# A change to a kernel

A Trainium2 kernel in raw Bass. Each change is traced through the code before it is run; then its result is given, and at the end why.

## The inputs

From the reference program:

~~~python
D_MODEL = 2048
BATCH = 1
SEQ = 256
DEPTH = 1
DN_HEADS = 16
DN_DK = 128
DN_DV = 128
DN_CONV = 4
DN_CHUNK = 64
DN_QK = DN_HEADS * DN_DK
DN_V = DN_HEADS * DN_DV
DA_HEADS = 16
DA_HEAD_DIM = 64
DA_V_DIM = 2 * DA_HEAD_DIM
DA_QK = DA_HEADS * 2 * DA_HEAD_DIM
DA_V = DA_HEADS * DA_V_DIM
Q_BLOCK = 128
D_FF = -(-8 * D_MODEL // (3 * 256)) * 256
DEEPNORM_ALPHA = (2 * DEPTH) ** 0.25
DEEPNORM_BETA = (8 * DEPTH) ** -0.25
LN_EPS = 1e-5
RMS_EPS = 1e-6
IN_SIZES = (DN_QK, DN_QK, DN_V, DN_V, DN_HEADS, DN_HEADS, DA_QK, DA_QK, DA_V, D_MODEL, D_MODEL)
D_IN = sum(IN_SIZES)
kernel_name = 'hybrid_gdn_diffattn_alibi_deepnorm'
_drawn_inputs = setup_inputs
def setup_inputs(seed: int = 0) -> dict:
    key = jax.random.key(seed)
    ks = jax.random.split(key, 16)
    f32 = jnp.float32
    bounds = _partition_bounds()
    def dense(k, shape, fan_in, gain=1.0):
        return jax.random.normal(k, shape, f32) * (gain * fan_in ** -0.5)
    col_scale = np.ones((D_IN,), np.float32)
    col_scale[bounds[2]:bounds[3]] = DEEPNORM_BETA
    col_scale[bounds[8]:bounds[9]] = DEEPNORM_BETA
    x = jax.random.normal(ks[0], (BATCH, SEQ, D_MODEL), f32)
    w_in = dense(ks[1], (DEPTH, D_MODEL, D_IN), D_MODEL) * jnp.asarray(col_scale)
    conv_w = dense(ks[2], (DEPTH, DN_CONV, 2 * DN_QK + DN_V), DN_CONV)
    a_log = jnp.log(jax.random.uniform(ks[3], (DEPTH, DN_HEADS), f32, 1.0, 16.0))
    dt = jnp.exp(jax.random.uniform(ks[4], (DEPTH, DN_HEADS), f32, math.log(1e-3), math.log(1e-1)))
    dt_bias = dt + jnp.log(-jnp.expm1(-dt))
    dn_norm_w = 1.0 + 0.02 * jax.random.normal(ks[5], (DEPTH, DN_DV), f32)
    da_lambda = 0.1 * jax.random.normal(ks[6], (DEPTH, 4, DA_HEAD_DIM), f32)
    da_norm_w = 1.0 + 0.02 * jax.random.normal(ks[7], (DEPTH, DA_V_DIM), f32)
    w_branch_a = dense(ks[8], (DEPTH, DN_V, D_MODEL), DN_V, DEEPNORM_BETA)
    w_branch_b = dense(ks[9], (DEPTH, DA_V, D_MODEL), DA_V, DEEPNORM_BETA)
    w_out = dense(ks[10], (DEPTH, D_MODEL, D_MODEL), D_MODEL, DEEPNORM_BETA)
    ln_g = 1.0 + 0.02 * jax.random.normal(ks[11], (DEPTH, 2, D_MODEL), f32)
    ln_b = 0.02 * jax.random.normal(ks[12], (DEPTH, 2, D_MODEL), f32)
    w_gate = dense(ks[13], (DEPTH, D_MODEL, D_FF), D_MODEL, DEEPNORM_BETA)
    w_up = dense(ks[14], (DEPTH, D_MODEL, D_FF), D_MODEL, DEEPNORM_BETA)
    w_down = dense(ks[15], (DEPTH, D_FF, D_MODEL), D_FF, DEEPNORM_BETA)
    return {'x': x, 'w_in': w_in, 'conv_w': conv_w, 'a_log': a_log, 'dt_bias': dt_bias,
            'dn_norm_w': dn_norm_w, 'da_lambda': da_lambda, 'da_norm_w': da_norm_w,
            'w_branch_a': w_branch_a, 'w_branch_b': w_branch_b, 'w_out': w_out,
            'ln_g': ln_g, 'ln_b': ln_b, 'w_gate': w_gate, 'w_up': w_up, 'w_down': w_down}
def setup_inputs(seed=0):
    import zlib
    import numpy as np
    out = dict(_drawn_inputs(seed))
    spreads = {}
    factors = {'a_log': 3.048, 'dn_norm_w': 8.0, 'da_lambda': 3.354, 'da_norm_w': 8.0}
    for name, (base, spread) in spreads.items():
        noise = np.random.default_rng([zlib.crc32(name.encode()), seed]).standard_normal(out[name].shape)
        drawn = base * np.exp(spread * noise) if base else spread * noise
        out[name] = __import__('jax').numpy.asarray(drawn.astype(out[name].dtype))
    for name, factor in factors.items():
        out[name] = (out[name] * factor).astype(out[name].dtype)
    return out
~~~

## The kernel

This version passes the check below. Parts that the changes do not touch are left out, as marked.

~~~python
import math
from contextlib import ExitStack
import numpy as np
import concourse.bass as bass
from concourse import mybir
F32 = mybir.dt.float32
I32 = mybir.dt.int32
F32R = mybir.dt.float32r
ALU = mybir.AluOpType
ACT = mybir.ActivationFunctionType
X = mybir.AxisListType.X
P = 128
D = 2048
SEQ = 256
TOK = SEQ // P
KC = D // P
HEADS = 16
HB = 4
NB = HEADS // HB
CH = 64
CONV = 4
D_FF = -(-8 * D // (3 * 256)) * 256
NG = 512
TK = 2
CONV_SLOTS = [(9, 12), (17, 20), (27, 30)]
DA_TURN = [(21, 23), (27, 29)]
DA_TURN_FIRST = [(10, 12), (18, 20)]
HEAD_SLOTS = [0, 6, 12, 18]
CK_SLOTS = [18, 20, 23, 25]
CONV_LINKS, DN_LINKS, DA_LINKS = 12, 54, 69
TPG = KC // TK
RING = 4
AHEAD = 3
ALPHA = 2.0 ** 0.25
LAMBDA_INIT = 0.8 - 0.6 * math.exp(0.0)
LN_EPS = 1e-5
RMS_EPS = 1e-6
FG = D_FF // NG
PIECES = [(0, 4), (4, 8), (8, FG)]
BODY = 4 * TPG
N_DN, N_DA = 0, NB * BODY
N_GB = N_DA + NB * BODY
N_BR = N_GB + BODY
N_OUT = N_BR + 2 * BODY
N_FFN = N_OUT + BODY
N_TILES = N_FFN + 2 * TPG * FG + 4 * (D_FF // P // TK)
LEVELS = 6
CONST = {}
# ... lines 49 to 53 left out
NCONST = _at
PARAM = {}
# ... lines 56 to 59 left out
NPARAM = _at
SC = {"beta": (0, 8), "g": (8, 16), "eg": (16, 24), "tail": (24, 32), "total": (32, 48)}
NSC = 48
def build(nc, xT, xrow, weights, w_ab, consts, early, params, lam_in, ln_in, out):
    ctx = ExitStack()
    def sb(name, shape, dt=F32):
        return ctx.enter_context(nc.sbuf_tensor(name, shape, dt))
    def sem(name):
        return ctx.enter_context(nc.semaphore(name))
    with ctx:
        act_x = sb("act_x", [P, 2, KC, SEQ], F32R)
        act_a = sb("act_a", [P, 2, KC, SEQ], F32R)
        dn = ExitStack()
        def tmp(name, shape):
            return dn.enter_context(nc.sbuf_tensor(name, shape, F32))
# ... lines 75 to 82 left out
        AT = tmp("AT", [P, 8, CH])
        QKT = tmp("QKT", [P, 8, CH])
        T = tmp("T", [P, 8, CH])
        TT = tmp("TT", [P, 8, CH])
# ... lines 87 to 89 left out
        S = tmp("S", [P, HB, P])
# ... lines 91 to 96 left out
        lnp = gates[:, 1]
# ... lines 98 to 118 left out
        pg = [[ctx.enter_context(nc.psum_tensor(f"pg{a}{t}", [P, NG], F32)) for t in range(TOK)] for a in range(2)]
        B = [ctx.enter_context(nc.psum_tensor(f"B{i}", [P, NG], F32)) for i in range(4)]
        def c(name):
            a, b = CONST[name]
            return cst[:, a:b]
        def s_(name):
            a, b = SC[name]
            return cur[:, a:b]
# ... lines 127 to 130 left out
        def bc(ap, n):
            return ap.unsqueeze(2).broadcast_to([P, ap.shape[1], n])
        def rep(ap, m):
            return ap.unsqueeze(1).broadcast_to([P, m, ap.shape[1]])
        xt4 = [cT[:, 0], cT[:, 1], cT[:, 2],
               kn[:, :, :, :].rearrange("p t h d -> p (t h d)").rearrange("p (h s) -> p h s", h=HB)]
        xres = [b[:, :, :].rearrange("p h s -> p (h s)").rearrange("p (t n) -> p t n", t=TOK) for b in (qT, kT)]
# ... lines 138 to 148 left out
        ln_full = sem("ln_full")
        xres_full = [sem("xres_full0"), sem("xres_full1")]
        xres_used = sem("xres_used")
# ... lines 152 to 162 left out
        N = {n: sem(n) for n in once + counted}
        class Chain:
            def __init__(self, eng, sm_, base=0):
                self.eng, self.sem, self.base, self.n = eng, sm_, base, 0
            def __call__(self, ins):
                self.n += 1
                ins.then_inc(self.sem, 1)
                self.eng.wait_ge(self.sem, self.base + self.n)
        def hi(buf, k, n, t0=0, t1=SEQ):
            return buf[:, 0, bass.ds(k, n), t0:t1]
        def lo(buf, k, n, t0=0, t1=SEQ):
            return buf[:, 1, bass.ds(k, n), t0:t1]
        def ffn_walk(eng, up, down):
            n, g, cnt = N_FFN, 4 * NB + 2 + NB + 2, NB
            up(n, g, cnt, None)
            with eng.Fori(1, 4) as f:
                up(n + 2 * TPG * f, g + f, cnt + f, (act_x, 4 * (f - 1)))
            up(n + 2 * TPG * 4, g + 4, cnt + 4, (act_x, 12))
            n, g, cnt = n + 2 * TPG * 5, g + 5, cnt + 5
            down(0, n, g, TPG, act_x, cnt, (act_b, 0))
            n, g = n + 4 * TPG, g + 2
            up(n, g, cnt, None)
            with eng.Fori(1, 3) as f:
                up(n + 2 * TPG * f, g + f, cnt + f, (act_b, 4 * f))
            up(n + 2 * TPG * 3, g + 3, cnt + 3, (act_b, 12))
            n, g, cnt = n + 2 * TPG * 4, g + 4, cnt + 4
            down(1, n, g, TPG, act_b, cnt, (act_x, 0))
            n, g = n + 4 * TPG, g + 2
            up(n, g, cnt, None)
            up(n + 2 * TPG, g + 1, cnt + 1, (act_x, 4))
            n, g, cnt = n + 4 * TPG, g + 2, cnt + 2
            down(2, n, g, 2 * (FG - 8), act_x, cnt, (act_x, 8))
        block = ctx.enter_context(nc.Block())
        @block.sync
        def _(sp):
            for i in range(4):
                sp.dma_start(xt4[i], xT[i]).then_inc(xt_full[i], 16)
                sp.dma_start(raw[:, i].rearrange("p k n -> p (k n)"), weights[i]).then_inc(raw_full[i], 16)
            sp.dma_start(w_sq[:, 0:NG], w_ab).then_inc(const_full, 16)
            sp.dma_start(cst[:, :], consts).then_inc(const_full, 16)
            sp.dma_start(par[:, :], params).then_inc(const_full, 16)
            sp.dma_start(u_sq[:, 0, 0:3, :].rearrange("p a b -> p (a b)"), early).then_inc(const_full, 16)
            sp.dma_start(vda[:, 0, 0:4 * CH], lam_in).then_inc(const_full, 16)
            total = weights.shape[0]
            for n in counted:
                sp.sem_inc(N[n], 1)
            def later(m):
                for r in range(RING):
                    sp.wait_ge(hi_done, RING * m + r - RING + 1)
                    sp.wait_ge(lo_done, RING * m + r - RING + 1)
                    sp.dma_start(raw[:, r].rearrange("p k n -> p (k n)"),
                                 weights[bass.ds(RING * m + r, 1)].rearrange("o p n -> (o p) n")
                                 ).then_inc(raw_full[r], 16)
            out_m = N_OUT // RING
            with sp.Fori(1, out_m) as m:
                later(m)
            sp.wait_ge(N["dve_oT2"], 1 + HEADS)
            for g in range(2):
                sp.dma_start(xres[g], xrow[g]).then_inc(xres_full[g], 16)
            at = out_m
            for g in range(2, 4):
                with sp.Fori(at, out_m + 2 * g - 1) as m:
                    later(m)
                at = out_m + 2 * g - 1
                sp.wait_ge(xres_used, g - 1)
                sp.dma_start(xres[g % 2], xrow[g]).then_inc(xres_full[g % 2], 16)
            sp.wait_ge(N["dve_m"], 1 + NB)
            sp.dma_start(lnp, ln_in[0]).then_inc(ln_full, 16)
            with sp.Fori(at, total // RING) as m:
                later(m)
            sp.wait_ge(N["dve_x1"], 8)
            sp.dma_start(lnp, ln_in[1]).then_inc(ln_full, 16)
            for i in range(8):
                cq, t = divmod(i, TOK)
                sp.wait_ge(N["dve_x1"], 8 + i + 1)
                sp.dma_start(out[0, t * P:(t + 1) * P, cq * NG:(cq + 1) * NG], y[:, t, cq * NG:(cq + 1) * NG]
                             ).then_inc(out_full, 16)
            sp.wait_ge(out_full, 16 * 8)
        @block.tensor
        def _(pe):
            def mm(o, l, r, start=True, stop=True):
                return nc.tensor.matmul(o, l, r, start=start, stop=stop)
            def gemm_tile(n, q, a, k0, pair, last):
                r = q % RING
                pe.wait_ge(hi_done, n + 1)
                pe.wait_ge(lo_done, n + 1)
                for k in range(TK):
                    for t in range(TOK):
                        xh = a[:, 0, k0 + k, t * P:(t + 1) * P]
# ... lines 252 to 254 left out
                        mm(pg[pair][t][:, :], xh, wlo[:, r, k, :], False, False)
                        end = mm(pg[pair][t][:, :], xl, whi[:, r, k, :], False, last and k == TK - 1)
                end.then_inc(tile_used, 1)
            def prologue(s):
# ... lines 259 to 271 left out
            def x_ready(s):
                if s < TPG and s % 2 == 0:
                    pe.wait_ge(x_hi, s // 2 + 1)
                    pe.wait_ge(x_lo, s // 2 + 1)
            def turn_conv(j, kind, half):
                pe.wait_ge(evac[[0, 1, 0][kind]], 2 * j + [1, 1, 2][kind])
                pe.wait_ge(N["dve_conv"], 1 + 6 * j + 2 * kind + half)
                if kind == half == 0 and not isinstance(j, int):
                    pe.wait_ge(N["dve_oT"], j)
                for i in range(2):
                    for t in range(TOK):
                        h = 2 * half + i
                        last = nc.tensor.transpose(B[0][:, i * SEQ + t * P:i * SEQ + (t + 1) * P],
                                                   hraw[:, t, h * P:(h + 1) * P], ident)
                last.then_inc(N["pe_conv"], 1)
            def dn_conv(j, s):
                for kind, slots in enumerate(CONV_SLOTS):
                    if s in slots:
                        turn_conv(j, kind, slots.index(s))
            def waits_end():
                pe.sem_inc(N["pe_passed"], 1)
# ... lines 293 to 427 left out
            def da_turn(j, which, half, e, first):
                pe.wait_ge(evac[e[0]], e[1])
                pe.wait_ge(N["act_qkT"], 1 + 4 * j + 2 * which + half)
                pe.wait_ge(N["dve_oT"], 1 + NB - 1 if first else 1 + NB)
                pe.wait_ge(N["dve_oT2"], 1 + HB * j - (1 if which == 0 and not first else 0))
                for i in range(2):
                    for t in range(TOK):
                        h = 2 * half + i
                        last = nc.tensor.transpose(B[0][:, i * SEQ + t * P:i * SEQ + (t + 1) * P],
                                                   hraw[:, t, h * P:(h + 1) * P], ident)
                last.then_inc(N["pe_qkT"], 1)
            def da_mix(j, s, turning):
              for h, s0 in enumerate(HEAD_SLOTS):
# ... lines 441 to 463 left out
                if s == s0 + 7:
                    if h == HB - 1 and turning:
                        pe.wait_ge(N["act_qkT"], 1 + 4 * (j + 1) + 2)
                    pe.wait_ge(N["dve_oh2"], 1 + HB * j + h + 1)
# ... lines 468 to 471 left out
                    last.then_inc(N["pe_oT2"], 1)
            def turn_rows(cnt):
                pe.wait_ge(N["dve_m"], 1 + cnt + 1)
                pe.wait_ge(N["dve_mT"], 1 + cnt)
                for t in range(TOK):
                    for i in range(4):
                        last = nc.tensor.transpose(B4[t][:, i, :], hraw[:, t, i * P:(i + 1) * P], ident)
                last.then_inc(N["pe_mT"], 1)
            def body(n, g, a, mixes=(), before=None):
                for i in range(4):
                    pair = i % 2
                    pe.wait_ge(evac[pair], g + i // 2)
                    for q in range(TPG):
                        s = i * TPG + q
                        if before:
                            before(s)
                        gemm_tile(n + s, s, a, TK * q, pair, q == TPG - 1)
                        for mix in mixes:
                            mix(s)
            body(0, 0, act_x, [prologue, lambda s: dn_conv(0, s)], x_ready)
            pe.wait_ge(N["act_tot"], 1)
            with pe.Fori(1, NB) as j:
                body(j * BODY, 2 * j, act_x, [lambda s: dn_mix(j - 1, s), lambda s: dn_conv(j, s)])
            def da_turns(j, s, first):
                for which, slots in enumerate(DA_TURN_FIRST if first else DA_TURN):
                    if s in slots:
                        g = which if first else which + 1
                        da_turn(j, which, slots.index(s), (g % 2, 2 * NB + 2 * j + g // 2 + 1), first)
            body(N_DA, 2 * NB, act_x, [lambda s: dn_mix(NB - 1, s), lambda s: da_turns(0, s, True)])
            with pe.Fori(1, NB) as j:
                body(N_DA + j * BODY, 2 * NB + 2 * j, act_x,
                     [lambda s: da_mix(j - 1, s, True), lambda s: da_turns(j, s, False)])
            body(N_GB, 4 * NB, act_x, [lambda s: da_mix(NB - 1, s, False)])
            def pair_of_groups(n, g, regs, after, x1=False):
                for i in range(2):
                    pe.wait_ge(evac[i], g)
                    for q in range(TPG):
                        if x1 and i == 0:
                            if q == 0:
                                turn_x1(0)
                            if q % 2 == 0:
                                pe.wait_ge(N["dve_x1T"], q + 2)
                            elif q < TPG - 1:
                                turn_x1(q // 2 + 1)
                        gemm_tile(n + i * TPG + q, q, regs[i], TK * q, i, q == TPG - 1)
                        if i == 0 and q == 1 and after:
                            after()
            pe.wait_ge(N["dve_oT2"], 1 + HEADS)
            g0 = 4 * NB + 2
            pair_of_groups(N_BR, g0, (act_a, act_b), None)
            with pe.Fori(1, NB) as j:
                pair_of_groups(N_BR + 2 * TPG * j, g0 + j, (act_a, act_b), lambda: turn_rows(j - 1))
            turn_rows(NB - 1)
            pe.wait_ge(N["dve_mT"], 1 + NB)
            body(N_OUT, g0 + NB, act_x)
            def turn_x1(cq):
                for t in range(TOK):
                    i = TOK * cq + t
                    pe.wait_ge(N["dve_x1"], i + 1)
                    if i >= 4:
                        pe.wait_ge(N["dve_x1T"], i - 3)
                    for q in range(4):
                        last = nc.tensor.transpose(B4[i % 4][:, q, :],
                                                   y[:, t, (4 * cq + q) * P:(4 * cq + q + 1) * P], ident)
                    last.then_inc(N["pe_x1T"], 1)
            def up(n, g, cnt, place):
                pair_of_groups(n, g, (act_a, act_a), (lambda: turn_rows(cnt - 1)) if place else None, isinstance(n, int) and n == N_FFN)
            def down(piece, n, g, tiles, buf, cnt, place):
                pe.wait_ge(N["dve_mT"], 1 + cnt - 1)
                for i in range(4):
                    pe.wait_ge(evac[i % 2], g + i // 2)
                    for q in range(tiles):
                        if piece == 2 and i == 0 and q == tiles - 2:
                            pe.wait_ge(N["dve_mT"], 1 + cnt)
                        gemm_tile(n + tiles * i + q, tiles * i + q, buf, TK * q, i % 2, q == tiles - 1)
                        if i == 0 and q == 1:
                            turn_rows(cnt - 1)
            ffn_walk(pe, up, down)
        @block.scalar
        def _(act):
            def copy(o, i, scale=1.0):
                return nc.scalar.activation(o, i, ACT.Copy, scale=scale)
            def split(n, s):
                if isinstance(n, int) and n + s + AHEAD >= N_TILES:
                    return
                rounds, r = divmod(s + AHEAD, RING)
                act.wait_ge(raw_full[r], (16 // RING) * n + 16 * (rounds + 1))
                act.wait_ge(tile_used, n + s)
                copy(whi[:, r], raw[:, r]).then_inc(hi_done, 1)
            for i in range(4):
                act.wait_ge(xt_full[i], 16)
                copy(act_x[:, 0, 4 * i:4 * i + 4, :], xt4[i]).then_inc(x_hi, 1)
                if i < AHEAD:
                    act.wait_ge(raw_full[i], 16)
                    copy(whi[:, i], raw[:, i]).then_inc(hi_done, 1)
            def prologue(s):
                if s == 2:
# ... lines 569 to 577 left out
                    nc.scalar.activation(pz[:, 1, :], pz[:, 1, :], ACT.Exp, scale=-1.0)
                    nc.scalar.activation(pz[:, 3, 0:HEADS], par[:, slice(*PARAM["alog"])], ACT.Exp
                                         ).then_inc(N["act_pro"], 1)
                    act.wait_ge(x_lo, 4)
                if s == 6:
# ... lines 583 to 594 left out
                    last.then_inc(N["act_tot"], 1)
            def rows_out(pair, dst, func=ACT.Copy, dyn=None):
                for t in range(TOK):
                    last = nc.scalar.activation(dst(t), pg[pair][t][:, :], func)
                last.then_inc(evac[pair], 1)
            def dn_evac(n, i, j):
                act.wait_ge(tile_used, n)
                if i < 3:
                    act.wait_ge(N["pe_conv"], 1 + 6 * j + 2 * i)
                    rows_out(i % 2, lambda t: hraw[:, t, :])
                else:
                    act.wait_ge(N["dve_oh"], 1 + j)
                    rows_out(1, lambda t: zs[:, t, :], ACT.Silu)
# ... lines 608 to 623 left out
            def dn_mix(j, s):
# ... lines 625 to 660 left out
                if s in (18, 19):
                    p = s - 18
                    act.wait_ge(N["pe_w"], 1 + 2 * j + p + 1)
                    c0 = (1 - p) * NG // 2
                    copy(w_sq[:, p * NG + c0:(p + 1) * NG], B[3][:, c0:]).then_inc(N["act_w"], 1)
                if s in (CK_SLOTS[1] + 2, CK_SLOTS[3] + 2):
                    t = (s - CK_SLOTS[1]) // 5
                    act.wait_ge(N["dve_o2"], 1 + 2 * j + t + 1)
                    nc.scalar.activation(kn[:, t], knT_o[:, t], ACT.Square).then_inc(N["act_osq"], 1)
                if s == 31:
                    for t in range(TOK):
                        act.wait_ge(N["pe_oT"], 1 + 2 * j + t + 1)
                        copy(hi(act_a, HB * j, HB, t * P, (t + 1) * P), B4[3 - 3 * t]).then_inc(N["act_oT"], 1)
            def body(n, evac_fn, mixes=()):
                for s in range(BODY):
                    split(n, s)
                    for mix in mixes:
                        mix(s)
                    if s % TPG == TPG - 1:
                        evac_fn(n + s + 1, s // TPG)
# ... lines 681 to 683 left out
            def da_evac(n, i, j, first):
# ... lines 685 to 696 left out
                if what == "g":
                    act.wait_ge(N["dve_oT"], 1 + NB)
                    rows_out(i % 2, lambda t: gates[:, 0, t, bass.ds(NG * j, NG)], ACT.Sigmoid)
            def da_turns(j, s, first):
                for which, slots in enumerate(DA_TURN_FIRST if first else DA_TURN):
                    if s in slots:
                        half = slots.index(s)
                        act.wait_ge(N["pe_qkT"], 1 + 4 * j + 2 * which + half + 1)
                        act.wait_ge(N["pe_s"], 1 + HB * j)
                        copy((qT, kT)[which][:, 2 * half:2 * half + 2, :],
                             B[0][:, :].rearrange("p (h s) -> p h s", h=2), CH ** -0.5 if which == 0 else 1.0
                             ).then_inc(N["act_qkT"], 1)
            def da_mix(j, s):
# ... lines 710 to 718 left out
              for h, s0 in enumerate(HEAD_SLOTS):
# ... lines 720 to 729 left out
                if s == s0 + 7:
                    act.wait_ge(N["pe_oT2"], 1 + HB * j + h + 1)
                    copy(hi(act_b, HB * j + h, 1), B[0][:, 0:SEQ].unsqueeze(1)).then_inc(N["act_oT2"], 1)
            body(N_DA, lambda n, i: da_evac(n, i, 0, True),
                 [lambda s: dn_mix(NB - 1, s), lambda s: da_turns(0, s, True)])
            with act.Fori(1, NB) as j:
                body(N_DA + BODY * j, lambda n, i: da_evac(n, i, j, False),
                     [lambda s: da_mix(j - 1, s), lambda s: da_turns(j, s, False)])
            def gb_evac(n, i):
                act.wait_ge(tile_used, n)
                rows_out(i % 2, lambda t: gates[:, 1, t, NG * i:NG * i + NG], ACT.Sigmoid)
            body(N_GB, gb_evac, [lambda s: da_mix(NB - 1, s)])
            def turn_rows(cnt, place):
                buf, k = place
                act.wait_ge(N["pe_mT"], 1 + cnt + 1)
                for t in range(TOK):
                    copy(hi(buf, k, 4, t * P, (t + 1) * P), B4[t]).then_inc(N["act_mT"], 1)
            def pair_of_groups(n, after):
                for s in range(2 * TPG):
                    split(n, s)
                    if s == 1 and after:
                        after()
            pair_of_groups(N_BR, None)
            with act.Fori(1, NB) as j:
                pair_of_groups(N_BR + 2 * TPG * j, lambda: turn_rows(j - 1, (act_x, 4 * (j - 1))))
            turn_rows(NB - 1, (act_x, 4 * (NB - 1)))
            for s in range(BODY):
                split(N_OUT, s)
            def normalize(i, cq):
                for t in range(TOK):
                    act.wait_ge(N["act_var"], i + 1)
                    yv = y[:, t, cq * NG:(cq + 1) * NG]
                    nc.scalar.activation(yv, yv, ACT.Identity, bias=sm[:, 60 + t:61 + t], scale=sm[:, 58 + t:59 + t]
                                         ).then_inc(N["act_xn"], 1)
            def split_x1(cq):
                for t in range(TOK):
                    i = TOK * cq + t
                    act.wait_ge(N["pe_x1T"], i + 1)
                    copy(act_a[:, 0, 4 * cq:4 * cq + 4, t * P:(t + 1) * P], B4[i % 4]).then_inc(N["act_x1T"], 1)
            def up(n, g, cnt, place):
                first = isinstance(n, int) and n == N_FFN
                if first:
                    normalize(0, 0)
                    normalize(0, 1)
                    split_x1(0)
                for s in range(2 * TPG):
                    split(n, s)
                    if first and s in (0, 2, 4):
                        if s < 4:
                            normalize(0, s // 2 + 2)
                        split_x1(s // 2 + 1)
                    if s == 1 and place:
                        turn_rows(cnt - 1, place)
                    if s == TPG - 1:
                        act.wait_ge(tile_used, n + TPG)
                        act.wait_ge(N["dve_m"], 1 + cnt)
                        for t in range(TOK):
                            last = nc.scalar.activation(vda[:, t, :], pg[0][t][:, :], ACT.Silu)
                        last.then_inc(evac[0], 1)
            def down(piece, n, g, tiles, buf, cnt, place):
                for s in range(4 * tiles):
                    split(n, s)
                    if s == 1:
                        turn_rows(cnt - 1, place)
            ffn_walk(act, up, down)
            for cq in range(4):
                normalize(1, cq)
        @block.vector
        def _(dve):
            V = nc.vector
            def tt(o, a, b, op):
                return V.tensor_tensor(o, a, b, op)
            def ts(o, a, s1, op0, s2=None, op1=None):
                if op1 is None:
                    return V.tensor_scalar(o, a, s1, None, op0)
                return V.tensor_scalar(o, a, s1, s2, op0, op1)
            def stt(o, a, s, b, op0, op1):
                return V.scalar_tensor_tensor(out=o, in0=a, scalar=s, in1=b, op0=op0, op1=op1)
            def rsqrt(ch, o, x):
                a = sm[:, 64:64 + x.shape[1]]
                ch(V.tensor_single_scalar(o.bitcast(I32), x.bitcast(I32), 1, ALU.logical_shift_right))
                ch(ts(o.bitcast(I32), o.bitcast(I32), -1.0, ALU.mult, float(0x5F3759DF), ALU.add))
                for _ in range(3):
                    ch(stt(a, o, -0.5, o, ALU.mult, ALU.mult))
                    ch(tt(a, a, x, ALU.mult))
                    ch(stt(o, a, 1.5, o, ALU.add, ALU.mult))
            def split(n, s):
                if isinstance(n, int) and n + s + AHEAD >= N_TILES:
                    return
                r = (s + AHEAD) % RING
                dve.wait_ge(hi_done, n + s + AHEAD + 1)
                dve.wait_ge(tile_used, n + s)
                tt(wlo[:, r], raw[:, r], whi[:, r], ALU.subtract).then_inc(lo_done, 1)
# ... lines 823 to 830 left out
            def prologue(s):
# ... lines 832 to 843 left out
                if s == 3:
# ... lines 845 to 856 left out
                    for t in range(TOK):
                        a = slice(t * HEADS, (t + 1) * HEADS)
                        pro(stt(g_all[:, a], e[:, a], -1.0, pz[:, 3, 0:HEADS], ALU.mult, ALU.mult))
                        g0 = SC["g"][0] + 4 * t
                        pro(V.tensor_copy(scal[:, :, g0:g0 + 4], g_all[:, a].rearrange("p (j h) -> p j h", h=HB)))
                    dve.wait_ge(N["act_lam"], 3)
                    ts(lam[:, 0:1], lam[:, 0:1], lam[:, 1:2], ALU.subtract, LAMBDA_INIT, ALU.add).then_inc(N["dve_pro"], 1)
            def dn_conv(j, s):
                if s == 4:
                    dve.wait_ge(N["act_tap"], 1 + 6 * j)
                    a0 = PARAM["conv"][0]
                    V.tensor_copy(cw[:, :, :, :].rearrange("p k h c -> p (k h c)").unsqueeze(1),
                                  par[:, a0:a0 + NB * 48].rearrange("p (j c) -> p j c", j=NB)
                                  [:, bass.ds(j, 1), :]).then_inc(N["dve_cw"], 1)
                for kind, slots in enumerate(CONV_SLOTS):
                    if s not in slots:
                        continue
# ... lines 874 to 876 left out
                    for back in range(1, CONV):
# ... lines 878 to 882 left out
                        if back == CONV - 1:
                            ins.then_inc(N["dve_conv"], 1)
                        else:
                            link(ins)
            def dn_mix(j, s, ch):
# ... lines 888 to 891 left out
                    tt(Pm[:, :, :], rep(c("upto"), 8), bc(s_("g"), CH), ALU.mult)
                    tt(TTb[:, :, :], rep(c("eye"), 8), bc(s_("beta"), CH), ALU.mult).then_inc(N["dve_rows"], 1)
                    ch(tt(sm[:, 16:24], s_("beta"), s_("eg"), ALU.mult))
                if s == 1:
                    dve.wait_ge(N["act_sqk"], 1 + j + 1)
                    dve.wait_ge(N["pe_w"], 1 + 2 * j)
                    ch(V.tensor_reduce(sm[:, 0:8], u8, X, ALU.add))
                    ch(ts(sm[:, 0:8], sm[:, 0:8], RMS_EPS, ALU.add))
                    rsqrt(ch, sm[:, 48:56], sm[:, 0:8])
                    for t in range(TOK):
                        last = tt(kn[:, t], B4[1 + t], bc(sm[:, 48 + 4 * t:52 + 4 * t], P), ALU.mult)
                    last.then_inc(N["dve_kn"], 1)
                if s == 4:
                    dve.wait_ge(N["dve_kn"], 1 + j + 1)
                    dve.wait_ge(N["pe_b"], 1 + 4 * j)
                    ch(tt(ktail8, kn8, bc(s_("tail"), P), ALU.mult))
                if s == 2:
                    dve.wait_ge(N["act_decay"], 1 + j + 1)
                    ch(tt(decm[:, :, :], decm[:, :, :], rep(c("incl"), 8), ALU.mult))
                    dve.wait_ge(N["pe_qss"], 1 + j + 1)
                    ts(sm[:, 56:64], B[3][:, 0:8], RMS_EPS, ALU.add, float(P), ALU.mult).then_inc(N["dve_rq"], 1)
                if s == 13:
                    dve.wait_ge(N["dve_rq"], 1 + j + 1)
                    rsqrt(ch, sm[:, 0:8], sm[:, 56:64])
                    ch(tt(sm[:, 8:16], sm[:, 0:8], sm[:, 0:8], ALU.mult))
                if s == 15:
                    dve.wait_ge(evac[1], 2 * j + 2)
                    ch(tt(zs8, zs8, rep(par[:, slice(*PARAM["dnw"])], 8), ALU.mult))
                if s == 5:
                    dve.wait_ge(N["pe_kq"], 1 + j + 1)
                    ch(tt(AT[:, :, :], B8[1], decm[:, :, :], ALU.mult))
                    ch(tt(QKT[:, :, :], B8[2], decm[:, :, :], ALU.mult))
                if s == 6:
                    dve.wait_ge(N["act_br"], 1 + j + 1)
                    tt(AT[:, :, :], AT[:, :, :], TTg[:, :, :], ALU.mult).then_inc(N["dve_at"], 1)
                    dve.wait_ge(N["dve_at"], 1 + j + 1)
                    ch(tt(TT[:, :, :], AT[:, :, :], rep(c("pairs"), 8), ALU.mult))
                    ch(tt(TT[:, :, :], rep(c("eye"), 8), TT[:, :, :], ALU.subtract))
                if s == 7:
                    dve.wait_ge(N["pe_p"], 1 + LEVELS * j + 1)
                    a0 = CONST["level"][0]
                    ch(tt(Pm[:, :, :], B8[1], rep(cst[:, a0:a0 + CH], 8), ALU.mult))
                    tt(T[:, :, :], rep(c("eye"), 8), Pm[:, :, :], ALU.subtract).then_inc(N["dve_t"], 1)
                if 8 <= s < 8 + 2 * (LEVELS - 1):
                    lv, odd = divmod(s - 6, 2)
                    a0 = CONST["level"][0] + lv * CH
                    if not odd:
                        dve.wait_ge(N["pe_p"], 1 + LEVELS * j + lv + 1)
                        tt(Pm[:, :, :], B8[1], rep(cst[:, a0:a0 + CH], 8), ALU.mult).then_inc(N["dve_p"], 1)
                    else:
                        dve.wait_ge(N["pe_t"], 1 + (LEVELS - 1) * j + lv)
                        ins = tt(TT[:, :, :], TT[:, :, :], B8[2], ALU.subtract)
# ... lines 944 to 952 left out
                for ck in range(4):
                    t, p = divmod(ck, 2)
                    a = slice(p * CH, (p + 1) * CH)
                    if s == CK_SLOTS[ck] and ck:
                        dve.wait_ge(N["pe_a"], 1 + 3 * j + ck)
                        dve.wait_ge(N["act_u"], 1 + j + 1)
# ... lines 959 to 985 left out
                if s == 31:
                    for t in range(TOK):
                        dve.wait_ge(N["act_oT"], 1 + 2 * j + t + 1)
                        tt(lo(act_a, HB * j, HB, t * P, (t + 1) * P), B4[3 - 3 * t],
                           hi(act_a, HB * j, HB, t * P, (t + 1) * P), ALU.subtract
                           ).then_inc(N["dve_oT" if t else "dve_oT0"], 1)
            def body(n, mixes=()):
                for s in range(BODY):
                    split(n, s)
                    for mix in mixes:
                        mix(s)
            def chained(name, base, fn, j, links, slots=BODY):
                ch = Chain(dve, N[name], 1 + base)
                def run(s):
                    fn(j, s, ch)
                    if s == slots - 1:
                        assert ch.n == links, (name, ch.n)
                return run
# ... lines 1004 to 1008 left out
            def da_mix(j, s, ch):
# ... lines 1010 to 1013 left out
              for h, s0 in enumerate(HEAD_SLOTS):
# ... lines 1015 to 1036 left out
                if s == s0 + 5:
# ... lines 1038 to 1041 left out
                    ch(tt(oh[:, :, :], B[3][:, 0:SEQ].rearrange("p (t d) -> p t d", t=TOK), bc(sm[:, 48:50], P),
                          ALU.mult))
                    stt(oh[:, :, :], oh[:, :, :], 1.0 - LAMBDA_INIT, rep(par[:, slice(*PARAM["daw"])], TOK),
                        ALU.mult, ALU.mult).then_inc(N["dve_oh2"], 1)
                if s == s0 + 7:
                    dve.wait_ge(N["act_oT2"], 1 + HB * j + h + 1)
                    tt(lo(act_b, HB * j + h, 1), B[0][:, 0:SEQ].unsqueeze(1), hi(act_b, HB * j + h, 1), ALU.subtract
                       ).then_inc(N["dve_oT2"], 1)
            body(N_DA, [chained("dn_chain", DN_LINKS * (NB - 1), dn_mix, NB - 1, DN_LINKS)])
            with dve.Fori(1, NB) as j:
                body(N_DA + BODY * j, [chained("da_chain", DA_LINKS * (j - 1), da_mix, j - 1, DA_LINKS)])
            body(N_GB, [chained("da_chain", DA_LINKS * (NB - 1), da_mix, NB - 1, DA_LINKS)])
            def turn_rows(cnt, place):
                buf, k = place
                for t in range(TOK):
                    dve.wait_ge(N["act_mT"], 1 + 2 * cnt + t + 1)
                    ins = tt(lo(buf, k, 4, t * P, (t + 1) * P), B4[t], hi(buf, k, 4, t * P, (t + 1) * P), ALU.subtract)
                ins.then_inc(N["dve_mT"], 1)
            def branch(n, j, turned):
                for s in range(2 * TPG):
                    split(n, s)
                    if s == 1 and turned:
                        turn_rows(j - 1, (act_x, 4 * (j - 1)))
                    if s == TPG - 1:
                        dve.wait_ge(tile_used, n + s + 1)
                        dve.wait_ge(N["pe_qkT"], 1 + 4 * NB)
                        dve.wait_ge(N["pe_mT"], 1 + j)
                        for t in range(TOK):
                            ins = tt(hraw[:, t, :], pg[0][t][:, :], gates[:, 0, t, bass.ds(NG * j, NG)], ALU.mult)
                        ins.then_inc(evac[0], 1)
                    if s == 2 * TPG - 1:
                        dve.wait_ge(tile_used, n + s + 1)
                        for t in range(TOK):
                            ins = tt(vda[:, t, :], pg[1][t][:, :], gates[:, 1, t, bass.ds(NG * j, NG)], ALU.mult)
                        ins.then_inc(evac[1], 1)
                        dve.wait_ge(evac[1], 4 * NB + 2 + j + 1)
                        tt(hraw[:, :, :], hraw[:, :, :], vda[:, :, :], ALU.add).then_inc(N["dve_m"], 1)
            branch(N_BR, 0, False)
            with dve.Fori(1, NB) as j:
                branch(N_BR + 2 * TPG * j, j, True)
            turn_rows(NB - 1, (act_x, 4 * (NB - 1)))
            for g in range(4):
                for q in range(TPG):
                    split(N_OUT, g * TPG + q)
                dve.wait_ge(tile_used, N_OUT + (g + 1) * TPG)
                dve.wait_ge(xres_full[g % 2], 16 * (g // 2 + 1))
                for t in range(TOK):
                    ins = stt(y[:, t, g * NG:(g + 1) * NG], xres[g % 2][:, t, :], ALPHA, pg[g % 2][t][:, :],
                              ALU.mult, ALU.add)
                ins.then_inc(evac[g % 2], 1)
                dve.wait_ge(evac[g % 2], 4 * NB + 2 + NB + g // 2 + 1)
                for t in range(TOK):
                    ins = V.bn_stats(lnst[:, t, g, :], y[:, t, g * NG:(g + 1) * NG])
                ins.then_inc(xres_used, 1)
            lnc = Chain(dve, N["ln_chain"])
            def moments():
                for t in range(TOK):
                    lnc(V.bn_aggr(lnmv[:, t, :], lnst[:, t, :, :].rearrange("p g s -> p (g s)")))
                lnc(ts(sm[:, 56:58], lnmv[:, :, 1], LN_EPS, ALU.add))
                rsqrt(lnc, sm[:, 58:60], sm[:, 56:58])
                stt(sm[:, 60:62], lnmv[:, :, 0], -1.0, sm[:, 58:60], ALU.mult, ALU.mult).then_inc(N["act_var"], 1)
            def gain(i, cq):
                a = slice(cq * NG, (cq + 1) * NG)
                for t in range(TOK):
                    dve.wait_ge(N["act_xn"], 8 * i + TOK * cq + t + 1)
                    lnc(tt(y[:, t, a], y[:, t, a], lnp[:, 0, a], ALU.mult))
                    tt(y[:, t, a], y[:, t, a], lnp[:, 1, a], ALU.add).then_inc(N["dve_x1"], 1)
            def split_x1(cq):
                for t in range(TOK):
                    i = TOK * cq + t
                    dve.wait_ge(N["act_x1T"], i + 1)
                    tt(act_a[:, 1, 4 * cq:4 * cq + 4, t * P:(t + 1) * P], B4[i % 4],
                       act_a[:, 0, 4 * cq:4 * cq + 4, t * P:(t + 1) * P], ALU.subtract).then_inc(N["dve_x1T"], 1)
            def up(n, g, cnt, place):
                first = isinstance(n, int) and n == N_FFN
                if first:
                    dve.wait_ge(xres_used, 4)
                    moments()
                    dve.wait_ge(ln_full, 16)
                    gain(0, 0)
                    split_x1(0)
                for s in range(2 * TPG):
                    split(n, s)
                    if first and s in (0, 2, 4):
                        gain(0, s // 2 + 1)
                    if first and s in (1, 3, 5):
                        split_x1((s + 1) // 2)
                    if s == 1 and place:
                        turn_rows(cnt - 1, place)
                dve.wait_ge(tile_used, n + 2 * TPG)
                dve.wait_ge(evac[0], g + 1)
                dve.wait_ge(N["pe_mT"], 1 + cnt)
                for t in range(TOK):
                    ins = tt(hraw[:, t, :], pg[1][t][:, :], vda[:, t, :], ALU.mult)
                ins.then_inc(N["dve_m"], 1)
                dve.wait_ge(N["dve_m"], 1 + cnt + 1)
                dve.sem_inc(evac[1], 1)
            def down_half(piece, n, g, i, tiles, cnt, place):
                for e in range(2):
                    for q in range(tiles):
                        split(n + 2 * tiles * i, e * tiles + q)
                        if i == e == 0 and q == 1:
                            turn_rows(cnt - 1, place)
                    dve.wait_ge(tile_used, n + 2 * tiles * i + (e + 1) * tiles)
                    for t in range(TOK):
                        yv = y[:, t, (2 * i + e) * NG:(2 * i + e + 1) * NG]
                        ins = stt(yv, yv, ALPHA if piece == 0 else 1.0, pg[e][t][:, :], ALU.mult, ALU.add)
                    ins.then_inc(evac[e], 1)
                    if piece == 2:
                        dve.wait_ge(evac[e], g + i + 1)
                        for t in range(TOK):
                            ins = V.bn_stats(lnst[:, t, 2 * i + e, :], y[:, t, (2 * i + e) * NG:(2 * i + e + 1) * NG])
                        lnc(ins)
            def down(piece, n, g, tiles, buf, cnt, place):
                for i in range(2):
                    down_half(piece, n, g, i, tiles, cnt, place)
            ffn_walk(dve, up, down)
            moments()
            dve.wait_ge(ln_full, 32)
            for cq in range(4):
                gain(1, cq)
def _constants():
    i = np.arange(P)
    same = (i[:, None] // CH == i[None, :] // CH)
    cc = np.arange(CH)
    ic = i % CH
    out = np.zeros((P, NCONST), np.float32)
    def put(name, a):
        out[:, slice(*CONST[name])] = a
    put("ident", np.eye(P))
    put("after", same & (i[:, None] > i[None, :]))
    put("same", same)
    put("upto", ic[:, None] <= cc[None, :])
    put("eye", ic[:, None] == cc[None, :])
    put("incl", cc[None, :] >= ic[:, None])
    lv = []
    for b in range(LEVELS):
        w = 1 << b
        lv.append((ic[:, None] // (2 * w) == cc[None, :] // (2 * w)) & (ic[:, None] // w % 2 == 1) & (cc[None, :] // w % 2 == 0))
    put("pairs", (ic[:, None] // 2 == cc[None, :] // 2) & (ic[:, None] % 2 == 0) & (cc[None, :] % 2 == 1))
    put("level", np.concatenate(lv, 1))
    d0 = (i[:, None] - i[None, :]).astype(np.float32)
    d1 = (P + i[:, None] - np.arange(SEQ)[None, :]).astype(np.float32)
    put("negdist", np.concatenate([np.where(d >= 0, -d, np.float32(-1e30)) for d in (d0, d1)], 1))
    put("slopes", np.broadcast_to(np.exp2(-8.0 * np.arange(1, HEADS + 1) / HEADS), (P, HEADS)))
    early = np.concatenate([same & (i[:, None] <= i[None, :]), np.broadcast_to(i[:, None] < CH, (P, P)),
                            np.broadcast_to(i[:, None] >= CH, (P, P))], 1).astype(np.float32)
    return out, early
def _tiles(w):
    k, n = w.shape
    return w.reshape(k // (TK * P), TK, P, n // NG, NG).transpose(3, 0, 2, 1, 4).reshape(n // NG, k // (TK * P), P, TK * NG)
def kernel(**inputs):
    import concourse.bacc as bacc
    from concourse.bass_utils import run_bass_kernel_spmd
    a = {k: np.asarray(v) for k, v in inputs.items()}
    x = a["x"][0]
    w = a["w_in"][0]
    qkv = HEADS * P
    at = {"q": 0, "k": qkv, "v": 2 * qkv, "z": 3 * qkv}
    ab = w[:, 4 * qkv:4 * qkv + 2 * HEADS]
    o = 4 * qkv + 2 * HEADS
    at.update({"aq": o, "ak": o + qkv, "av": o + 2 * qkv, "ga": o + 3 * qkv, "gb": o + 3 * qkv + D})
    order = [(n, j) for j in range(NB) for n in ("k", "v", "q", "z")]
    order += [(n, 0) for n in ("aq", "ak", "av", "ga")]
    order += [(n, j) for j in range(1, NB) for n in ("ga", "aq", "ak", "av")]
    order += [("gb", j) for j in range(NB)]
    stream = [_tiles(w[:, at[n] + NG * j:at[n] + NG * (j + 1)])[0] for n, j in order]
    wa, wb, wo = (_tiles(a[n][0]) for n in ("w_branch_a", "w_branch_b", "w_out"))
    for j in range(NB):
# ... lines 1211 to 1213 left out
    def ups(f0, f1):
        for f in range(f0, f1):
            stream.append(wg[f])
            stream.append(wu[f])
    def down(p):
        f0, f1 = PIECES[p]
        for g in range(4):
            stream.append(wd[g][2 * f0:2 * f1])
# ... lines 1222 to 1229 left out
    def wide(v):
        return np.broadcast_to(v.reshape(1, -1), (P, v.size))
# ... lines 1232 to 1234 left out
    ln_in = np.stack([np.broadcast_to(np.stack([a["ln_g"][0, i], a["ln_b"][0, i]]), (P, 2, D)) for i in range(2)])
# ... lines 1236 to 1244 left out
    for name, v in data.items():
        arrays["in_" + name] = np.ascontiguousarray(v)
        aps.append(nc.dram_tensor("in_" + name, v.shape, mybir.dt.from_np(v.dtype), kind="ExternalInput").ap())
    aps.append(nc.dram_tensor("out", (1, SEQ, D), F32, kind="ExternalOutput").ap())
# ... lines 1249 to 1252 left out
~~~

## The check

Each version is built for the chip and then run in the instruction-level simulator with its race detector on. The run must end, and the outputs must be finite and agree with the reference within bounds. A version can fail by a data race, a semaphore race, a deadlock, NaN or inf, wrong values, a read of memory that it has not written, or a refusal by the build. The simulator fills memory that was never written with NaN and refuses most reads of bytes that still belong to an earlier tile. The race detector takes semaphore waits and drains, with what follows from them, as order. Queue order serves between TensorE's matmuls and transposes, except in the row-tile case below; on another engine it does not order a compute instruction's write after an earlier compute instruction's read, whatever the distance. It also counts as data races, when nothing orders them, two engines on one PSUM bank and 32-partition quadrant, reads included; two matmuls from different row tiles of one tiling mode into one bank and quadrant; and two Pool instructions in which different Q7 cores both read or both write the same 16 partitions, the cores being counted from each operand's start partition. A wait on an engine's compute instruction covers its earlier compute instructions. Most reads of SBUF or PSUM bytes last written under another tensor's name are refused, padding included.

## Change 1, to the kernel above

~~~diff
--- before.py
+++ after.py
@@ -22,7 +22,7 @@
 D_FF = -(-8 * D // (3 * 256)) * 256
 NG = 512
 TK = 2
-CONV_SLOTS = [(9, 12), (17, 20), (27, 30)]
+CONV_SLOTS = [(9, 12), (17, 20), (26, 29)]
 DA_TURN = [(21, 23), (27, 29)]
 DA_TURN_FIRST = [(10, 12), (18, 20)]
 HEAD_SLOTS = [0, 6, 12, 18]
@@ -219,15 +219,18 @@
             sp.wait_ge(N["dve_oT2"], 1 + HEADS)
             for g in range(2):
                 sp.dma_start(xres[g], xrow[g]).then_inc(xres_full[g], 16)
-            at = out_m
-            for g in range(2, 4):
-                with sp.Fori(at, out_m + 2 * g - 1) as m:
-                    later(m)
-                at = out_m + 2 * g - 1
-                sp.wait_ge(xres_used, g - 1)
-                sp.dma_start(xres[g % 2], xrow[g]).then_inc(xres_full[g % 2], 16)
-            sp.wait_ge(N["dve_m"], 1 + NB)
-            sp.dma_start(lnp, ln_in[0]).then_inc(ln_full, 16)
+            for i in range(6):
+                later(out_m + i)
+                if i == 1:
+                    sp.wait_ge(N["dve_m"], 1 + NB)
+                if 1 <= i < 5:
+                    a = slice((i - 1) * NG, i * NG)
+                    sp.dma_start(lnp[:, :, a], ln_in[0, :, :, a]).then_inc(ln_full, 16)
+                if i in (3, 5):
+                    g = (i + 1) // 2
+                    sp.wait_ge(xres_used, g - 1)
+                    sp.dma_start(xres[g % 2], xrow[g]).then_inc(xres_full[g % 2], 16)
+            at = out_m + 6
             with sp.Fori(at, total // RING) as m:
                 later(m)
             sp.wait_ge(N["dve_x1"], 8)
@@ -521,9 +524,10 @@
             pair_of_groups(N_BR, g0, (act_a, act_b), None)
             with pe.Fori(1, NB) as j:
                 pair_of_groups(N_BR + 2 * TPG * j, g0 + j, (act_a, act_b), lambda: turn_rows(j - 1))
-            turn_rows(NB - 1)
-            pe.wait_ge(N["dve_mT"], 1 + NB)
-            body(N_OUT, g0 + NB, act_x)
+            def merged_ready(s):
+                if s in (0, TPG - 2):
+                    pe.wait_ge(N["dve_mT"], 1 + NB - (s == 0))
+            body(N_OUT, g0 + NB, act_x, [lambda s: turn_rows(NB - 1) if s == 1 else None], merged_ready)
             def turn_x1(cq):
                 for t in range(TOK):
                     i = TOK * cq + t
@@ -752,9 +756,10 @@
             pair_of_groups(N_BR, None)
             with act.Fori(1, NB) as j:
                 pair_of_groups(N_BR + 2 * TPG * j, lambda: turn_rows(j - 1, (act_x, 4 * (j - 1))))
-            turn_rows(NB - 1, (act_x, 4 * (NB - 1)))
             for s in range(BODY):
                 split(N_OUT, s)
+                if s == 1:
+                    turn_rows(NB - 1, (act_x, 4 * (NB - 1)))
             def normalize(i, cq):
                 for t in range(TOK):
                     act.wait_ge(N["act_var"], i + 1)
@@ -910,7 +915,7 @@
                     ch(tt(decm[:, :, :], decm[:, :, :], rep(c("incl"), 8), ALU.mult))
                     dve.wait_ge(N["pe_qss"], 1 + j + 1)
                     ts(sm[:, 56:64], B[3][:, 0:8], RMS_EPS, ALU.add, float(P), ALU.mult).then_inc(N["dve_rq"], 1)
-                if s == 13:
+                if s == 22:
                     dve.wait_ge(N["dve_rq"], 1 + j + 1)
                     rsqrt(ch, sm[:, 0:8], sm[:, 56:64])
                     ch(tt(sm[:, 8:16], sm[:, 0:8], sm[:, 0:8], ALU.mult))
@@ -1079,10 +1084,11 @@
             branch(N_BR, 0, False)
             with dve.Fori(1, NB) as j:
                 branch(N_BR + 2 * TPG * j, j, True)
-            turn_rows(NB - 1, (act_x, 4 * (NB - 1)))
             for g in range(4):
                 for q in range(TPG):
                     split(N_OUT, g * TPG + q)
+                    if g == 0 and q == 1:
+                        turn_rows(NB - 1, (act_x, 4 * (NB - 1)))
                 dve.wait_ge(tile_used, N_OUT + (g + 1) * TPG)
                 dve.wait_ge(xres_full[g % 2], 16 * (g // 2 + 1))
                 for t in range(TOK):
@@ -1117,7 +1123,7 @@
                 if first:
                     dve.wait_ge(xres_used, 4)
                     moments()
-                    dve.wait_ge(ln_full, 16)
+                    dve.wait_ge(ln_full, 64)
                     gain(0, 0)
                     split_x1(0)
                 for s in range(2 * TPG):
@@ -1157,7 +1163,7 @@
                     down_half(piece, n, g, i, tiles, cnt, place)
             ffn_walk(dve, up, down)
             moments()
-            dve.wait_ge(ln_full, 32)
+            dve.wait_ge(ln_full, 80)
             for cq in range(4):
                 gain(1, cq)
 def _constants():
~~~

### Trace

1. The hunks in order.
 - `CONV_SLOTS` third pair goes from (27, 30) to (26, 29): bank `B[0]`, `hraw`, `pe_conv`, `dve_conv`.
 - SP: two `Fori` loops become six unrolled `later` calls. The load of `lnp` splits into four 512-column DMAs, moved earlier: `ln_full`, `xres_used`, `xres_full`, `dve_m`.
 - PE: `turn_rows(NB - 1)` moves to slot 1 of the `N_OUT` body, with `merged_ready` waits on `dve_mT`: `B4[0]`, `B4[1]`, `hraw`, `act_x` chunks 12 to 15.
 - ACT: the same turn moves after slot 1.
 - DVE: `rsqrt` of `sm[:, 56:64]` moves from slot 13 to slot 22.
 - DVE: the same turn moves after split 1 of group 0.
 - `ln_full` waits change from 16 to 64 and from 32 to 80.

2. Conv slots. Group 2 ends at s = 23, where ACT's `rows_out` raises `evac[0]` to 2j+2. PE at s = 26 waits `evac[0]` >= 2j+2, so `hraw` holds the third projection before the transposes. It also waits `dve_conv` >= 1+6j+4+half, so `B[0]` has been consumed. All printed users take the slot from the same constant. Does the earlier slot touch something else in `B[0]`? At s = 31 ACT and DVE read `B4[3 - 3 * t]`, which is `B4[0]` for t = 1. The conv turns now end at 29 instead of 30, farther from that use. The PE lines that write `B4[0]` for `pe_oT`, and the conv tap waits on ACT and DVE, are left out. The printed lines leave no cycle; this remains an unseen risk.

3. SP numbers. BODY = 32, N_DA = 128, N_GB = 256, N_BR = 288, N_OUT = 352, `out_m` = 88, N_FFN = 384. N_TILES = 384+176+88 = 648, so m runs to 161. The six calls cover m = 88 to 93, then `at` = 94: no tile is skipped or doubled. Python integers in `bass.ds(RING * m + r, 1)` are legal, as integer `k` in `hi` is.

4. Can the `dve_m` wait after `later(89)` deadlock? That call loads tiles 356 to 359, the last after `lo_done` >= 356, which is DVE's `split(N_OUT, 0)`. That split follows `branch` with j = 3, whose last add raises `dve_m` to 5. The wait is therefore met by work already issued, and earlier tiles need nothing later from SP.

5. `xres_used` >= 1 stands after m = 91 (tiles to 367). Group 0 needs splits 0 to 7, tiles 355 to 362, all loaded. `xres_used` >= 2 stands after m = 93 (tiles to 375); group 1 needs splits to 15, tile 370. Group 2 waits `xres_full[0]` >= 32: `xrow[2]` is issued at i = 3, and its splits reach tile 378, loaded by m = 94, after a wait that group 1 meets. Group 3 waits `xres_full[1]` >= 32, issued at i = 5. No cycle. The overwrite of `xres[0]` follows `bn_stats` with `xres_used`, after `evac[0]` covered its readers; likewise `xres[1]`.

6. `lnp` is `gates[:, 1]`. Its last printed reader is the `vda` multiply in branch 3. That raises `evac[1]`, DVE waits on it, and the add then raises `dve_m` to 5, before the first chunk. So the moved DMA has no write-after-read race. The chunks are columns 0:512, 512:1024, 1024:1536 and 1536:2048, each [P, 2, 512] on both sides, disjoint and complete. The Trainium skill's DMA page says DMAs on one queue are not ordered and an intermediate count proves nothing; the wait is for the full 64, all four, before any `gain`. The fifth load goes out after `dve_x1` >= 8, which follows that wait and the reads, and the second `gain` waits 80. Closed.

7. The turn on PE. `merged_ready(0)` waits 1+4-1 = 4, so merges 0 to 2 have filled chunks 0 to 11 of `act_x`. Tiles q = 0 to 5 read chunks 0 to 11. At s = 6 the wait is for 5, before chunks 12 and 13 are read; q = 7 reads 14 and 15. Groups 1 to 3 come later. `before(s)` runs ahead of `gemm_tile`, so the count is in time. DVE increments `dve_mT` after `act_mT`, so both halves are covered.

8. Is there a cycle around slot 1? PE tile 353 needs `hi_done` and `lo_done` of 354, both met by branch splits. Then `turn_rows(3)` waits `dve_m` >= 5 and `dve_mT` >= 4, both from branch 3. ACT's split 1 handles tile 356, needing raw 356 (`later(89)`, r = 0, `lo_done` >= 353) and `tile_used` >= 353: PE tile 352. ACT then waits `pe_mT` >= 5. DVE's split 1 follows ACT's, then it waits `act_mT` for 3 (8, then 9). PE tiles 354 and 355 need splits up to 355, and 356 needs split 1; 357 needs split 2, after the turn. PE at s = 6 waits a turn already reachable. No cycle.

9. Memory around the turn. `B4[0]` and `B4[1]` were read by merge 2, covered by `dve_mT` >= 4. `hraw` is next written in `up`, behind `pe_mT` >= 1+4. Chunks 12 to 15 of `act_x` are written while PE reads 0 to 11: disjoint; older reads precede `pe_mT`. The `pg` banks differ from `B4`, and tile 352 waits `evac[0]` >= 22, branch 3's count.

10. Does something read `sm[:, 0:8]` or `sm[:, 8:16]` between slots 13 and 22? At slot 15 the work uses `zs8` and `dnw`; printed slots 14 to 17 do not use them. The squares for the output norm appear on ACT at s = 22 and 27, behind `dve_o2`, so a norm combining them belongs at 22 or later, and the moved block precedes the chunk loop in source. `sm[:, 56:64]` is written at slot 2 and no printed `dn_mix` line reuses it before 22. The chain executes the same number of links, so the total of 54 stands. The scratch at `sm[:, 64:72]` is chained. The consumer lines are left out.

11. No printed line fails. The riskiest new access is the early `lnp` DMA over `gates[:, 1]`, closed by `sp.wait_ge(N["dve_m"], 1 + NB)`, with the deferred read of chunk 12 closed by the `dve_mT` wait at `TPG - 2`. What remains is unseen: an early reader of `sm[:, 0:16]` would give wrong values, and an unseen conv user could block. The forecast is a pass.

Verdict before the run: it passes the check (chance of passing: 82 in 100).

### Result

The version passed the check.

## Why change 1 passed

A near version deadlocked:

~~~text
DeadlockException: Deadlock detected!
simulate(): machine quiescent with 5 timeline(s) still parked — deadlock:
  Core 0: SP waits for DVE, DVE waits for ACT, ACT waits for SP.
  The program has branches, so an instruction said to be still to come may never run.
  Core 0: SP is stuck at I-184 (EventSemaphore, just before kernel.py:213): dve_m (Sem196) is 4 and must be >= 5. DVE I-12958 (TensorTensor, kernel.py:805) adds 1 on each pass of its loop, and DVE is stuck in that loop at I-12928; 8 more instructions would add to it.
[cut]
~~~

From that version to this one:

~~~diff
--- before.py
+++ after.py
@@ -220,10 +220,11 @@
             for g in range(2):
                 sp.dma_start(xres[g], xrow[g]).then_inc(xres_full[g], 16)
-            sp.wait_ge(N["dve_m"], 1 + NB)
             for i in range(6):
                 later(out_m + i)
-                if i < 4:
-                    sp.dma_start(lnp[:, :, i * NG:(i + 1) * NG], ln_in[0, :, :, i * NG:(i + 1) * NG]
-                                 ).then_inc(ln_full, 16)
+                if i == 1:
+                    sp.wait_ge(N["dve_m"], 1 + NB)
+                if 1 <= i < 5:
+                    a = slice((i - 1) * NG, i * NG)
+                    sp.dma_start(lnp[:, :, a], ln_in[0, :, :, a]).then_inc(ln_full, 16)
                 if i in (3, 5):
                     g = (i + 1) // 2
~~~

The easiest place to break was where SP waits for the last branch merge. `branch` with j = 3 starts at tile 336, and its splits cover tiles 339 to 354. `later(88)` loads tiles 352 to 355, so DVE's split at s = 13 (tile 352) needs it. The merge that raises `dve_m` to 5 comes only after the split at s = 15.

In the near version `sp.wait_ge(N["dve_m"], 1 + NB)` stood before every `later(out_m + i)`. SP then held tile 352 back until a merge that needs that tile. The message shows SP at `dve_m` 4 (1 + 3 merges), DVE inside its loop, and the cycle SP, DVE, ACT, SP. Its cut part may name the pair; likely ACT waits on `raw_full[0]` in `split`, and DVE on `hi_done`.

Here `if i == 1:` puts the wait after `later(88)` and `later(89)`. The last DMA of `later(89)` itself waits for `lo_done` 356. That is `split(N_OUT, 0)`, which DVE issues after the branch loop, so nothing SP still holds back is needed for `dve_m` 5. The same wait still comes before the first `lnp` DMA over `gates[:, 1]`.

The deciding rule, that a producer must not wait on work needing what it has yet to load, follows from the code and agrees with the message.

The trace in hindsight. The forecast was right. Step 4 decided it: the recount gives `lo_done` 356 for the last load of `later(89)`, that is tile 355, split after branch 3 has raised `dve_m` to 5. Step 8 recounts too: PE needs `dve_m` 5 and `dve_mT` 4, and DVE needs `act_mT` 8, then 9. Step 11 ranked the early `lnp` write as riskiest, while the near run shows the place of the same wait to be the delicate point; step 4 had closed that. Step 2 (conv users) and step 10 (readers of `sm[:, 0:16]`) rested partly on left-out lines. The result settles both doubts for the simulator; a run on a chip is not run.

To carry over. When a wait is moved earlier in the queue that loads a ring, count which tiles the awaited work still consumes, split lead (`AHEAD`) included, and check that their loads are issued before the wait.
